# A change to a kernel

A Trainium2 kernel in Tile. Each change is traced through the code before it is run; then its result is given, and at the end why.

## The inputs

From the reference program:

~~~python
D_MODEL = 1024
BATCH = 1
SEQ = 512
DEPTH = 2
HEAD_DIM = 64
MIX_WIDTH = D_MODEL
ATT_Q_HEADS = (MIX_WIDTH // 2) // HEAD_DIM
ATT_KV_HEADS = 2
ATT_GROUP = ATT_Q_HEADS // ATT_KV_HEADS
ATT_WIDTH = ATT_Q_HEADS * HEAD_DIM
ATT_KV_WIDTH = ATT_KV_HEADS * HEAD_DIM
WINDOW = 128
BLOCK = 128
RWKV_HEADS = (MIX_WIDTH // 4) // HEAD_DIM
RWKV_WIDTH = RWKV_HEADS * HEAD_DIM
DECAY_LORA = 64
ICLR_LORA = 64
GATE_LORA = 128
RWKV_GN_EPS = 64e-5
CONV_WIDTH = MIX_WIDTH - ATT_WIDTH - RWKV_WIDTH
CONV_K = 3
ATT_PROJ_WIDTH = ATT_WIDTH + 2 * ATT_KV_WIDTH
RWKV_SIZES = (RWKV_WIDTH, RWKV_WIDTH, RWKV_WIDTH, DECAY_LORA, ICLR_LORA, GATE_LORA)
RWKV_PROJ_WIDTH = 3 * RWKV_WIDTH + DECAY_LORA + ICLR_LORA + GATE_LORA
CONV_PROJ_WIDTH = 3 * CONV_WIDTH
PROJ_WIDTH = ATT_PROJ_WIDTH + RWKV_PROJ_WIDTH + CONV_PROJ_WIDTH
D_FF = 2816
N_MOD = 9
EPS = 1e-6
DEPTH_2 = 1
DSA_PATTERNS = ((128, 1), (512, 4), (2048, 16))
DSA_GROUPS = 3
DSA_HEADS = 8
DSA_HEAD_DIM = 64
DSA_BLOCK = 128
def setup_inputs(seed=0):
    out = dict(first_inputs(seed))
    for name, value in second_inputs(seed + 1).items():
        if name != "x":
            out[name + "_2"] = value
    return out
def setup_inputs(seed=0):
    import zlib
    import numpy as np
    out = dict(_drawn_inputs(seed))
    spreads = {}
    factors = {'att_q_gain': 6.126,
     'att_k_gain': 6.606,
     'att_sinks': 3.67,
     'rwkv_w_w2': 8.0,
     'rwkv_a0': 3.192,
     'rwkv_a_w2': 3.246,
     'rwkv_gn_w': 3.021,
     'rwkv_gn_b': 8.0,
     'gdn_norm_w_2': 6.229,
     'w_up_a_2': 2.825}
    for name, (base, spread) in spreads.items():
        noise = np.random.default_rng([zlib.crc32(name.encode()), seed]).standard_normal(out[name].shape)
        drawn = base * np.exp(spread * noise) if base else spread * noise
        out[name] = jnp.asarray(drawn.astype(out[name].dtype))
    for name, factor in factors.items():
        out[name] = (out[name] * factor).astype(out[name].dtype)
    return out
~~~

## The kernel

This version passes the check below. Parts that the changes do not touch are left out, as marked.

~~~python
from contextlib import ExitStack
import numpy as np
import concourse.bass as bass
import concourse.tile as tile
from concourse import mybir
F32 = mybir.dt.float32
F32R = mybir.dt.float32r
ACT = mybir.ActivationFunctionType
ALU = mybir.AluOpType
PSUM = bass.MemoryType.PSUM
MUL, ADD, SUB, MAX, MIN = ALU.mult, ALU.add, ALU.subtract, ALU.max, ALU.min
D = 1024
T = 512
FF_PARTS = ((0, 8), (8, 7), (15, 7))
NEG = -1.0e30
DECAY_SCALE = float(np.exp(-0.5))
_PRM = {}
_n = 0
for _name, _w in (
    [
        (f"{v}{l}", w)
        for l in range(2)
# ... lines 23 to 30 left out
    _PRM[_name] = (_n, _w)
    _n += _w
NPRM = _n
_CST = {}
_n = 0
for _name, _w in (
    ("ones", 128), ("cols", 4), ("bones", 128), ("ident", 128), ("m_att", 256), ("m_gram", 128), ("m_16", 64),
    ("m_32", 64), ("eye16", 256), ("seg", 512), ("m_dsa", 256), ("m_d4", 128), ("m_d16", 128), ("eye64", 64),
    ("sel", 512), ("n_gram", 128),
):
    _CST[_name] = (_n, _w)
    _n += _w
NCST = _n
NCST1 = _CST["m_dsa"][0]
def _constants():
    f = np.float32
    o = {}
    p = np.arange(128)
    o["ident"] = np.eye(128)
    o["ones"] = np.ones((128, 128))
    o["bones"] = (p[:, None] // 64 == p[None, :] // 64)
    q, k = p[:, None], p[None, :]
    prev_a, cur = np.where(k > q, 0, NEG), np.where(k <= q, 0, NEG)
    o["m_att"] = np.concatenate([prev_a, cur], 1)
    o["m_dsa"] = np.concatenate([np.where(k >= q, 0, NEG), cur], 1)
    o["m_d4"] = cur
    o["m_d16"] = np.where((k <= q) & (k % 4 == q % 4), 0, NEG)
    s, t = (p % 64)[:, None], np.arange(64)[None, :]
    o["m_gram"] = np.concatenate([s < t, s <= t], 1)
    sb, tb = s // 16, t // 16
    o["n_gram"] = np.where(o["m_gram"], 0, NEG)
# ... lines 62 to 64 left out
    o["eye16"] = np.tile(np.eye(16).reshape(1, 256), (128, 1))
    o["seg"] = np.tile((np.arange(512) % 64 != 0)[None], (128, 1))
    sel = np.zeros((128, 4, 128))
# ... lines 68 to 76 left out
    o["cols"] = np.tile(np.array([[10 * np.log(2.0), 1.0, 0.0, 0.0]]), (128, 1))
    rope = np.stack([np.tile(cos.T, (2, 1)), np.tile(sin.T, (2, 1))], 1)
    return np.concatenate([np.asarray(o[n], f).reshape(128, w) for n, (_, w) in _CST.items()], 1), rope
def _fm(v):
    return np.ascontiguousarray(np.asarray(v).reshape(-1, 128).T)
def _blocks(w):
    k, f = w.shape
    return w.reshape(k // 128, 128, f // 128, 128).transpose(2, 1, 0, 3)
def _layout(i):
# ... lines 86 to 90 left out
    for l in range(2):
        for n in ("b_ada", "g_ffn1", "g_mix", "g_ffn2"):
            prm[f"{n}{l}"] = _fm(a[n][l])
        prm[f"qg{l}"] = np.tile(a["att_q_gain"][l], 2)[:, None]
        prm[f"kg{l}"] = np.tile(a["att_k_gain"][l], 2)[:, None]
        prm[f"sink{l}"] = np.tile(a["att_sinks"][l][None], (128, 1))
# ... lines 97 to 107 left out
    prm["gnw"] = np.tile(a["gdn_norm_w_2"][0], 2)[:, None]
# ... lines 109 to 119 left out
    att, rw, cv = np.arange(768), 768 + np.arange(1024), 1792 + np.arange(768)
    cols = np.concatenate([rw, 512 + np.arange(128), qperm, 640 + np.arange(128),
                           cv[256:384], cv[512:640], cv[384:512], cv[640:768], cv[0:256]])
    d["mix_in"] = np.stack([_blocks(a["w_mix_in"][l][:, cols]) for l in range(2)])
    rows = np.concatenate([qperm, 768 + np.arange(256)])
    d["mix_oa"] = np.stack([_blocks(a["w_mix_out"][l][rows]) for l in range(2)])
# ... lines 126 to 134 left out
    d["in_z"] = np.concatenate([_blocks(w[:, 4608:5120]), _blocks(w[:, 6656:7168])])
    d["in_gate"] = np.stack([_blocks(w[:, 7184:8208]), _blocks(w[:, 8208:9232])])
    d["up"] = np.stack([_blocks(a["w_up_a_2"][0]), _blocks(a["w_up_b_2"][0])], 2)
    d["out2"] = _blocks(a["w_out_2"][0])
    return {n: np.ascontiguousarray(v) for n, v in d.items()}
class _Arena:
    home = {}
    def __init__(self, pool=None, n=0, shape=None, dt=None, name=""):
        self.free_ = []
        self.own(*[pool.tile(shape, dt, tag=f"{name}{i}", name=f"{name}{i}") for i in range(n)])
    def own(self, *tiles):
        for t in tiles:
            _Arena.home[id(t)] = self
        self.free_.extend(tiles)
    def some(self, n):
        a = _Arena()
        a.own(*[self.get() for _ in range(n)])
        return a
    def get(self):
        return self.free_.pop(0)
    @staticmethod
    def put(*tiles):
        for t in tiles:
            _Arena.home[id(t)].free_.append(t)
class _Stream:
    def __init__(self, gen):
        self.gen, self.value, self.owed = gen, None, 0.0
    def _step(self):
        try:
            return next(self.gen)
        except StopIteration as e:
            self.gen, self.value = None, e.value
    def pieces(self, us):
        self.owed += us
        while self.gen and self.owed > 0:
            c = self._step()
            if c is None:
                self.owed = 0.0
                break
            self.owed -= c
            yield c
    def push(self, gen):
        old = self.gen
        def both():
            yield from gen
            return (yield from old) if old else None
        self.gen = both()
    def take(self, us):
        for _ in self.pieces(us):
            pass
    def until(self, done):
        while not done():
            assert self._step() is not None or done()
    def rest(self):
        while self.gen:
            c = self._step()
            assert c is not None or not self.gen
            yield c or 0.0
    def finish(self):
        for _ in self.rest():
            pass
        return self.value
def _c8(x):
    return x.rearrange("p (c s) -> p c s", s=64)
def _flat(x):
    return x.rearrange("p a b -> p (a b)")
class _Net:
    def __init__(self, ctx, tc, io):
        self.tc, self.nc, self.io = tc, tc.nc, io
        e = ctx.enter_context
        self.cp = e(tc.tile_pool(name="const", bufs=1))
        gp = e(tc.tile_pool(name="fixed", bufs=1))
        self.res = [gp.tile([128, T], F32, tag=f"res{k}", name=f"res{k}") for k in range(8)]
        self.H = _Arena(gp, 16, [128, T], F32R, "hn")
        self.G = _Arena(gp, 8, [128, T], F32, "g")
        self.S = _Arena(gp, 16, [128, 64], F32, "sm")
        self.wp = e(tc.tile_pool(name="w", bufs=WBUF))
        self.pd = e(tc.tile_pool(name="pd", bufs=2, space=PSUM))
        self.pr = e(tc.tile_pool(name="pr", bufs=3, space=PSUM))
        self.pa = e(tc.tile_pool(name="pa", bufs=2, space=PSUM))
        self.px = e(tc.tile_pool(name="px", bufs=1, space=PSUM))
        self.dp = e(tc.tile_pool(name="scratch", bufs=1, space=bass.MemoryType.DRAM))
        nc = self.nc
        self.prm = self.cp.tile([128, NPRM], F32, name="prm")
        self.cst = self.cp.tile([128, NCST1], F32, name="cst")
        nc.sync.dma_start(self.prm, io["prm"])
        n0 = _CST["bones"][0]
        nc.sync.dma_start(self.cst[:, :n0], io["cst"][:, :n0])
        self.ahead, self.primed, self.fill, self.behind = [], [], _Stream(None), False
        self.mod = [self.cp.tile([128, 72], F32, name=f"mod{l}") for l in range(2)]
    def P(self, name, j=None, n=1):
        o, w = _PRM[name]
        return self.prm[:, o:o + w] if j is None else self.prm[:, o + j:o + j + n]
    def C(self, name):
        o, w = _CST[name]
        return self.cst[:, o:o + w] if o < NCST1 else self.cst2[:, o - NCST1:o - NCST1 + w]
    def psum(self, kind):
        pool = {"d": self.pd, "r": self.pr, "a": self.pa, "x": self.px}[kind]
        return pool.tile([128, T], F32, tag=kind, name=f"p{kind}")
    def tt(self, o, a, b, op, eng=None):
        (eng or self.nc.vector).tensor_tensor(o, a, b, op=op)
    def ts(self, o, a, s0, s1, op0, op1=None, eng=None):
        e = eng or self.nc.vector
        if op1 is None:
            e.tensor_scalar(o, a, s0, None, op0=op0)
        else:
            e.tensor_scalar(o, a, s0, s1, op0=op0, op1=op1)
    def stt(self, o, a, s, b, op0, op1):
        self.nc.vector.scalar_tensor_tensor(o, a, s, b, op0=op0, op1=op1)
    def act(self, o, a, f, **kw):
        self.nc.scalar.activation(o, a, f, **kw)
    def mm(self, o, a, b, start=True, stop=True):
        ins = self.nc.tensor.matmul(o, a, b, start=start, stop=stop)
        if self.behind:
            self.behind = False
            self.pin(ins)
    def take(self, us):
        if us > 0 and self.fill.gen:
            self.behind = False
            self.fill.take(us)
            self.behind = PIN
    def split(self, x, A, eng=None, scale=1.0):
        h, l = A.get(), A.get()
        self.act(h, x, ACT.Copy, scale=scale)
        if scale == 1.0:
            self.tt(l, x, h.bitcast(F32), SUB, eng)
        else:
            self.stt(l, x, scale, h.bitcast(F32), MUL, SUB)
        return h, l
    def load(self, src, n, now=False, into=None):
        nc = self.nc
        if self.ahead and not now:
            return self.ahead.pop(0)
        raw = self.wp.tile([128, 1024], F32, tag="raw", name="raw", bufs=4)
        nc.sync.dma_start(raw[:, :n], src)
        if into:
            wh, wl = into
        else:
            wh = self.wp.tile([128, 1024], F32R, tag="wh", name="wh")
            wl = self.wp.tile([128, 1024], F32R, tag="wl", name="wl")
        nc.scalar.activation(wh[:, :n], raw[:, :n], ACT.Copy)
        nc.gpsimd.tensor_tensor(wl[:, :n], raw[:, :n], wh[:, :n].bitcast(F32), op=SUB)
        return wh, wl
    def mm3_(self, ps, w, xs, off=0, first=True, last=True):
        wh, wl = w
        n = len(xs)
        for k, (xh, xl) in enumerate(xs):
            c = slice(off + k * 128, off + k * 128 + 128)
            self.mm(ps, wh[:, c], xh, first and k == 0, False)
            self.mm(ps, wl[:, c], xh, False, False)
            self.mm(ps, wh[:, c], xl, False, last and k == n - 1)
            yield 0.65
    def mm3(self, *a, **kw):
        _Stream(self.mm3_(*a, **kw)).finish()
    def block_(self, src, xs, kind="d"):
        if self.primed:
            return self.primed.pop(0)
        w = self.load(_flat(src), len(xs) * 128)
        ps = self.psum(kind)
        yield from self.mm3_(ps, w, xs)
        return ps
    def block(self, *a, **kw):
        return _Stream(self.block_(*a, **kw)).finish()
    def log_exp(self):
        self.tables = self.nc.scalar.preload_act_table_set("natural_log_exp_and_others")
        self.pin(self.tables)
    def pin(self, ins):
        self.tc.keep_in_program_order(ins)
    def rsqrt(self, ss, scale, eps, A, floor=False, late=False, cols=slice(None)):
        tiles = A.get(), A.get(), A.get()
        v, y, u = (z[:, cols] for z in tiles)
        ss = ss[:, cols]
        ins = self.nc.vector.tensor_scalar(v, ss, scale, eps, op0=MUL, op1=MAX if floor else ADD)
        if late:
            self.pin(ins)
        with self.tc.issue_after(self.tables.ins):
            if floor:
                self.act(y, v, ACT.Ln, scale=float(2 ** 20))
                self.act(y, y, ACT.Exp, scale=-0.5, bias=self.C("cols")[:, 0:1])
            else:
                self.act(y, v, ACT.Ln)
                self.act(y, y, ACT.Exp, scale=-0.5)
        self.tt(u, y, v, MUL)
        self.tt(u, u, y, MUL)
        self.ts(u, u, -0.5, 1.5, MUL, ADD)
        self.tt(y, y, u, MUL)
        A.put(tiles[0], tiles[2])
        return tiles[1]
    def sums(self):
        nc, G = self.nc, self.G
        acc = None
        ps = self.psum("x")
# ... lines 327 to 342 left out
        nc, G, res = self.nc, self.G, self.res
        hv = (slice(0, T // 2), slice(T // 2, T))
        acc, sq = G.get(), G.get()
# ... lines 346 to 355 left out
        def piece(n, h):
            f, c = order[n], hv[h]
            last[f](h, c)
            if n == 0 and not done:
                return self.act(acc[:, c], res[f][:, c], ACT.Square)
            z = G.get()
            self.act(z[:, c], res[f][:, c], ACT.Square)
            if n == len(order) - 1:
                kept[h] = z
            else:
                self.tt(acc[:, c], acc[:, c], z[:, c], ADD)
                G.put(z)
        def total(h):
            ps = self.psum("xa"[h])
            self.mm(ps[:, hv[h]], self.C("ones"), acc[:, hv[h]], True, False)
            self.mm(ps[:, hv[h]], self.C("ones"), kept[h][:, hv[h]], False, True)
            G.put(kept[h])
            return self.rsqrt(ps, 1.0 / D, 1e-6, G, cols=hv[h])
# ... lines 374 to 376 left out
        n0 = max(1, len(order) // 3)
# ... lines 378 to 395 left out
        ps = [self.psum(kind) for _, kind in blocks]
# ... lines 397 to 422 left out
    def drop(self, pairs):
        for h, l in pairs:
            self.H.put(h, l)
    def ada(self, l, b, late=False):
        raw = self.early.tile([128, D], F32, tag="ada", name="ada", bufs=self.nada)
        self.nc.sync.dma_start(raw, self.io["w_ada"][l, b])
        ins = self.nc.vector.tensor_tensor_reduce(raw, raw, self.ca, 1.0, self.P(f"b_ada{l}", b), MUL, ADD, self.mod[l][:, b:b + 1])
        if late:
            self.pin(ins)
    def modulation(self, l, i, gname):
        g = self.cp.tile([128, 8], F32, name=f"gain{l}{i}")
        m = self.mod[l]
        self.stt(g, m[:, 24 * i + 8:24 * i + 16], 1.0, self.P(f"{gname}{l}"), ADD, MUL)
        return g, m[:, 24 * i:24 * i + 8]
    def gate(self, l, i, half):
        s = self.cp.tile([128, 8], F32, name=f"gate{l}{i}")
        self.ts(s, self.mod[l][:, 24 * i + 16:24 * i + 24], 1.0, half, ADD, MUL)
        return s
    def add_res(self, f, ps, s):
        self.stt(self.res[f], ps, s[:, f:f + 1], self.res[f], MUL, ADD)
    def ffn(self, l, n, hn, i, fill, turn):
        with self.tc.tile_pool(name=f"{n}{l}", bufs=1, reuse_waits="tile") as pool:
            A = _Arena(pool, 16, [128, T], F32R, "act")
            F = _Arena(pool, 4, [128, T], F32, "f")
# ... lines 447 to 473 left out
            for f in range(end, 8):
                w = [pool.tile([128, m * 128], F32R, name=f"last{f}{x}") for x in "hl"]
                last[f] = self.later(f, self.load(_flat(self.io[f"{n}_out{p}"][l, f]), m * 128, into=w), acts, s, "dr"[f % 2])
            return turn(last, list(range(end)))
    def later(self, f, w, xs, s, kind, off=0):
        def do(h, c):
            ps = self.psum(kind)
            self.mm3(ps[:, c], w, [(xh[:, c], xl[:, c]) for xh, xl in xs], off=off)
            if s is None:
                self.tt(self.res[f][:, c], self.res[f][:, c], ps[:, c], ADD)
            else:
                self.stt(self.res[f][:, c], ps[:, c], s[:, f:f + 1], self.res[f][:, c], MUL, ADD)
        return do
    def _diag(self, d):
        return bass.AP(d.tensor, d.offset, [[1040, 128], [64, 16], [1, 16]])
    def _full(self, d, u, h):
        return bass.AP(d.tensor, d.offset + (2 * u + h) * 33280, [[64, 64], [4160, 8], [1, 64]])
    def zero_scratch(self):
# ... lines 492 to 495 left out
        for i in range(2):
            for n in range(3):
                d = self.dp.tile([4 * 33280], F32, tag=f"scr{i}{n}", name=f"scr{i}{n}")
                if n:
                    for r in range(2):
                        nc.sync.dma_start(d[r * 65536:(r + 1) * 65536].rearrange("(p f) -> p f", p=128), z)
                    nc.sync.dma_start(d[131072:133120].rearrange("(p f) -> p f", p=128), z[:, :16])
                self.scr.append(d)
        self.G.put(z)
        n0 = _CST["bones"][0]
        nc.sync.dma_start(self.cst[:, n0:], self.io["cst"][:, n0:NCST1])
    def invert(self, ns, A, which, mix):
        nc = self.nc
        inv, lev = (INV, LEV) if mix else (INV2, LEV2)
        dn, dx, dxt = self.scr[3 * which:3 * which + 3]
        b3 = lambda z: z[:, :256].rearrange("p (i j) -> p i j", i=16)
        tl, tx, tm = A.get(), A.get(), A.get()
        lb, x, xt = b3(tl), b3(tx), tx[:, 256:512].rearrange("p (i j) -> p i j", i=16)
        hv = (slice(0, 64), slice(64, 128))
        for u in range(2):
            for h in range(2):
                nc.scalar.dma_start(self._full(dn, u, h), _c8(ns[u])[hv[h]])
        nc.scalar.dma_start(lb, self._diag(dn))
        nc.vector.tensor_copy(x, b3(self.C("eye16")))
        self.take(inv[0])
        for j in range(15):
            n, m = 15 - j, j + 1
            t3 = tm[:, :n * m].rearrange("p (i c) -> p i c", i=n)
            self.tt(t3, lb[:, j, j + 1:16].unsqueeze(2).to_broadcast([128, n, m]),
                    x[:, j, 0:m].unsqueeze(1).to_broadcast([128, n, m]), MUL)
            self.tt(x[:, j + 1:16, 0:m], x[:, j + 1:16, 0:m], t3, SUB)
            self.take(inv[1])
        nc.vector.tensor_copy(xt, x.rearrange("p i j -> p j i"))
        A.put(tl, tm)
        X, XT = [], []
        for src, scr, dst in ((x, dx, X), (xt, dxt, XT)):
            nc.scalar.dma_start(self._diag(scr), src)
            for u in range(2):
                f = A.get()
                for h in range(2):
                    nc.scalar.dma_start(_c8(f)[hv[h]], self._full(scr, u, h))
                dst.append(f)
        A.put(tx)
        self.take(inv[2])
        bm = lambda m: self.C(m).unsqueeze(1).to_broadcast([128, 8, 64])
        for n, mask in enumerate(("m_16", "m_32")):
            for u in range(2):
                if n == 0:
                    nm = A.get()
                    self.tt(_c8(nm), _c8(ns[u]), bm(mask), MUL, nc.gpsimd)
                else:
                    nm = ns[u]
                    self.tt(_c8(nm), _c8(nm), bm(mask), MUL, nc.gpsimd)
                z = A.get()
                nc.scalar.copy(z, self.quad8(nm, X[u]))
                A.put(nm)
                self.take(lev)
                if n == 0:
                    ps = self.quad8(XT[u], z)
                    self.tt(X[u], X[u], ps, SUB)
                    self.take(lev)
                ps = self.quad8(z, XT[u])
                self.tt(XT[u], XT[u], ps, SUB)
                A.put(z)
                self.take(lev)
        A.put(*X)
        return XT
    def quad8(self, a, b):
        ps = self.psum("r")
        p, a, b = _c8(ps), _c8(a), _c8(b)
        for c in range(8):
            for h in (slice(0, 64), slice(64, 128)):
                self.mm(p[h, c], a[h, c], b[h, c])
        return ps
    def trans8(self, a, kind="r"):
        ident = self.C("ident")
        ps = self.psum(kind)
        p, a = _c8(ps), _c8(a)
        for c in range(8):
            self.mm(p[64:128, c], a[64:128, c], ident[64:128, 64:128])
            self.nc.tensor.transpose(p[0:64, c], a[0:64, c], ident[0:64, 0:64])
        return ps
    def rwkv(self, l, hn, A):
        nc = self.nc
        one = self.cp.tile([128, 16], F32, name=f"rw{l}")
# ... lines 581 to 607 left out
        gd = mixed[7]
        gm = self.C("m_gram").rearrange("p (x s) -> p x s", x=2)
        hv = (slice(0, 64), slice(64, 128))
        take = self.take
        pairs = []
        for b in range(2):
            R, K, V = mixed[b], mixed[2 + b], mixed[4 + b]
# ... lines 615 to 620 left out
            self.act(einc, cl, ACT.Exp)
            self.act(einv, cl, ACT.Exp, scale=-1.0)
            A.put(lw, cl)
            self.ts(a, a, 0.5, 0.5, MUL, ADD)
            sq = A.get()
            self.act(sq, K, ACT.Square, scale=self.P(f"k_k{l}", b))
            ps = self.psum("r")
            self.mm(ps, self.C("bones"), sq)
            A.put(sq)
            rn = self.rsqrt(ps, 1.0, 1e-24, A, floor=True)
            take(PREP[1])
            kk, kf = A.get(), A.get()
            self.stt(kk, K, self.P(f"k_k{l}", b), rn, MUL, MUL)
            self.ts(kf, a, self.P(f"k_a{l}", b), ka1[:, b:b + 1], MUL, ADD)
            self.tt(K, K, kf, MUL)
            A.put(rn)
            self.stt(kf, R, self.P(f"r_k{l}", b), K, MUL, MUL)
            ps = self.psum("r")
            self.mm(ps, self.C("bones"), kf)
            A.put(kf)
            bon = A.get()
            self.tt(bon, V, ps, MUL)
            take(PREP[2])
            ei, kk3 = _c8(einc), _c8(kk)
            KR = [A.get(), A.get()]
# ... lines 646 to 693 left out
        XT = self.invert([d["N"] for d in pairs], A, l, True)
# ... lines 695 to 724 left out
        for b, d in enumerate(pairs):
# ... lines 726 to 728 left out
            for c in range(8):
                q, cc = c // 4, c % 4
                for h in hv:
                    if c:
                        self.mm(ps[h, c], _c8(d["S"])[h, c], d["KRv"][q][h, cc, 1], True, False)
                    self.mm(ps[h, c], _c8(d["U"])[h, c], _c8(d["Arb"])[h, c], not c, True)
            A.put(d["Arb"], d["S"], d["U"], d["einc"], *d["KR"])
            take(TAIL)
            y, sq = d["yp"], A.get()
            self.tt(y, y, pf, ADD)
            pm = self.psum("r")
            self.mm(pm, self.C("bones"), y)
            self.stt(y, pm, -1.0 / 64, y, MUL, ADD)
            self.act(sq, y, ACT.Square)
            take(TAIL)
            pv = self.psum("r")
            self.mm(pv, self.C("bones"), sq)
            rs = self.rsqrt(pv, 1.0 / 64, 64e-5, A)
            take(TAIL)
            self.stt(y, y, self.P(f"gn_w{l}", b), rs, MUL, MUL)
            self.stt(y, y, self.P(f"gn_b{l}", b), d["bon"], ADD, ADD)
            pg = self.psum("r")
            self.mm(pg, g2[:, b * 128:b * 128 + 128], gd)
            self.tt(y, y, pg, MUL)
            take(TAIL)
            A.put(sq, rs, d["bon"])
            out.append(y)
        A.put(gd, lora)
        return out
    def head_norm(self, ps, gain, A):
        nc = self.nc
        q, sq = A.get(), A.get()
        nc.scalar.copy(q, ps)
        self.act(sq, ps, ACT.Square)
        pss = self.psum("a")
        self.mm(pss, self.C("bones"), sq)
        A.put(sq)
        y = self.rsqrt(pss, 1.0 / 64, 1e-6, A)
        self.stt(q, q, gain, y, MUL, MUL)
        A.put(y)
        return q
    def attention_(self, l, hn, A):
        nc = self.nc
        qg = self.cp.tile([128, 1], F32, name=f"qgs{l}")
        self.ts(qg, self.P(f"qg{l}"), 0.125, None, MUL)
        blk = lambda b: self.block_(self.io["mix_in"][l, b], hn)
        ident = self.C("ident")
        kn = self.head_norm((yield from blk(8)), self.P(f"kg{l}"), A)
        yield 0.86
        qn = []
        for g in range(4):
            qn.append(self.head_norm((yield from blk(9 + g)), qg, A))
            yield 0.86
        vf, vt = A.get(), A.get()
        nc.scalar.copy(vf, (yield from blk(13)))
        ps = self.psum("a")
# ... lines 785 to 791 left out
    def scores(self, l, A, i, kv, kn, qn):
# ... lines 793 to 796 left out
        P = [A.get(), A.get()]
# ... lines 798 to 820 left out
        ident = self.C("ident")
# ... lines 822 to 856 left out
    def conv_(self, l, hn, A):
        nc = self.nc
        blk = lambda b: self.block_(self.io["mix_in"][l, b], hn)
        us = []
        for cc in range(2):
# ... lines 862 to 864 left out
            self.tt(cs, cs, h, MUL)
            w = lambda j: self.P(f"conv{l}", 2 * j + cc)
            self.ts(y, cs, w(2), None, MUL)
            self.stt(y[:, 1:], cs[:, :T - 1], w(1), y[:, 1:], MUL, ADD)
            self.stt(y[:, 2:], cs[:, :T - 2], w(0), y[:, 2:], MUL, ADD)
            A.put(cs)
            us.append(y)
        for cc in range(2):
            b = yield from blk(18 + cc)
            self.tt(us[cc], us[cc], b, MUL)
        return us
    def mix(self, l, hn, turn):
        with self.tc.tile_pool(name=f"mix{l}", bufs=1, reuse_waits="tile") as pool:
            A = _Arena(pool, NMIX, [128, T], F32, "m")
            tags = {id(t): f"m{i}" for i, t in enumerate(A.free_)}
            part = lambda: pool.tile([128, T], F32R, tag=tags[id(A.get())], name="part")
            g = [self.G.get() for _ in range(8)]
            A.own(*g)
            B = A.some(17)
            s = self.gate(l, 1, 1.0)
            def side():
                kn, qn, vt = yield from self.attention_(l, hn, B)
                dense = _Stream(self.conv_(l, hn, B))
                ya = yield from self.attend_(l, B, kn, qn, vt, dense)
                yield from dense.rest()
                yc = dense.value
                self.drop(hn)
                ys = [(self.H.get(), self.H.get()) for _ in range(4)]
                for i, y in enumerate(ya):
                    c = slice(i * 128, i * 128 + 128)
                    for q, (yh, yl) in enumerate(ys):
                        yq = y[:, q * 128:q * 128 + 128]
                        self.act(yh[:, c], yq, ACT.Copy)
                        self.tt(yl[:, c], yq, yh[:, c].bitcast(F32), SUB)
                ys += [self.split(y, self.H) for y in yc]
                B.put(*ya, *yc)
                for f in range(8):
                    ps = yield from self.block_(self.io["mix_oa"][l, f], ys)
                    self.add_res(f, ps, s)
                return ys
            self.fill = _Stream(side())
            yr = self.rwkv(l, hn, A)
            ys = self.fill.finish()
            self.fill = _Stream(None)
            self.drop(ys)
            A.put(*yr)
            assert len(A.free_) + len(B.free_) == NMIX + 8, (len(A.free_), len(B.free_))
            A.own(*B.free_)
            A.free_ = [t for t in A.free_ if not any(t is z for z in g) and not any(t is z for z in yr)]
            self.G.own(*[t for t in g if not any(t is z for z in yr)])
            yh = []
            for y in yr:
                h, lo = part(), part()
                self.act(h, y, ACT.Copy)
                self.tt(lo, y, h.bitcast(F32), SUB)
                yh.append((h, lo))
            last = {}
            for q in range(2):
                for r in range(2):
                    w = part(), part()
                    self.load(_flat(self.io["mix_ob"][l, q][:, 2 * r:2 * r + 2].rearrange("p f a b -> p f (a b)")), 512, into=w)
                    for f2 in range(2):
                        f = 4 * q + 2 * r + f2
                        last[f] = self.later(f, w, yh, s, "dr"[f % 2], off=256 * f2)
            out = turn(last, [])
            self.G.own(*[t for t in g if any(t is z for z in yr)])
            return out
    def gdn_gates(self, hn, A):
        ps = self.block(self.io["in_ba"], hn)
        be, x = A.get(), A.get()
        r0, r1 = slice(0, 8), slice(32, 40)
        prm = self.P("ad")
        self.act(be[r0], ps[r0], ACT.Tanh, scale=0.5)
        self.ts(be[r0], be[r0], 0.5, 0.5, MUL, ADD)
        self.act(x[r1], ps[r1], ACT.Identity, bias=prm[r1, 1:2])
        return be, x
    def gdn_decay(self, x, A):
# ... lines 942 to 944 left out
        G, e = A.get(), A.get()
# ... lines 946 to 950 left out
        na = self.cp.tile([128, 1], F32, name="na")
# ... lines 952 to 956 left out
    def gdn_conv_(self, b, hn, A):
        ps = yield from self.block_(self.io["in_gdn"][b], hn)
        y, th = A.get(), A.get()
        w = lambda j: self.P("conv2", 12 * j + b)
        self.act(y, ps, ACT.Copy, scale=w(3))
        for s in (1, 2, 3):
            self.stt(y[:, s:], ps[:, :T - s], w(3 - s), y[:, s:], MUL, ADD)
        self.act(th, y, ACT.Tanh, scale=0.5)
        self.stt(y, th, 1.0, y, ADD, MUL)
        A.put(th)
        return y
    def l2(self, y, f, A, kind):
        sq = A.get()
        self.act(sq, y, ACT.Square, scale=0.5)
        ps = self.psum(kind)
        self.mm(ps, self.C("bones"), sq)
        A.put(sq)
        rn = self.rsqrt(ps, 1.0, 1e-6, A)
        self.stt(y, y, 0.5 * f, rn, MUL, MUL)
        A.put(rn)
    def diag8(self, bc, out, A):
        t = A.get()
        self.tt(_c8(t), _c8(bc), self.C("eye64").unsqueeze(1).to_broadcast([128, 8, 64]), MUL)
        self.nc.vector.tensor_reduce(out, _c8(t), op=ADD, axis=mybir.AxisListType.X)
        A.put(t)
    def gdn_proj_(self, p, hn, A):
        q = yield from self.gdn_conv_(p, hn, A)
        k = yield from self.gdn_conv_(4 + p, hn, A)
        v = yield from self.gdn_conv_(8 + p, hn, A)
        return q, k, v
    def gdn_prep_(self, p, qkv, be, G, A, kind):
        nc = self.nc
        hv = (slice(0, 64), slice(64, 128))
        gm = self.C("n_gram").rearrange("p (x s) -> p x s", x=2)
        sel = self.C("sel").rearrange("p (q m) -> p q m", q=4)
        bc8 = lambda col, w=64: col.unsqueeze(2).to_broadcast([128, 8, w])
        q, k, v = qkv
# ... lines 994 to 997 left out
        col = self.cp.tile([128, 32], F32, name=f"gcol{p}")
        gc, bcol, ekl = col[:, 0:8], col[:, 8:16], col[:, 16:24]
        ps = self.psum(kind)
# ... lines 1001 to 1006 left out
        ps = self.psum(kind)
# ... lines 1008 to 1020 left out
        KQ = [A.get(), A.get()]
# ... lines 1022 to 1045 left out
        ps = self.trans8(k, kind)
# ... lines 1047 to 1049 left out
        ps = self.trans8(v, kind)
# ... lines 1051 to 1054 left out
    def gdn(self, half, pairs, A, O):
# ... lines 1056 to 1058 left out
        XT = self.invert([d["N"] for d in pairs], A, half, False)
# ... lines 1060 to 1089 left out
        for u, d in enumerate(pairs):
# ... lines 1091 to 1093 left out
            for c in range(8):
                for h in hv:
                    if c:
                        self.mm(ps[h, c], _c8(d["S"])[h, c], _c8(d["qe"])[h, c], True, False)
                    self.mm(ps[h, c], _c8(d["U"])[h, c], _c8(d["At"])[h, c], c == 0, True)
            A.put(d["S"], d["qe"], d["U"], d["At"])
            take(TAIL2)
            y, sq = O.get(), A.get()
            nc.scalar.copy(y, pf)
            self.act(sq, pf, ACT.Square)
            self.log_exp()
            pv = self.psum("r")
            self.mm(pv, self.C("bones"), sq)
            A.put(sq)
            rs = self.rsqrt(pv, 1.0 / 64, 1e-6, A)
            self.stt(y, y, self.P("gnw"), rs, MUL, MUL)
            A.put(rs)
            take(TAIL2)
            out.append(y)
        return out
    def dsa_v_(self, half, hn, A, kinds):
        out = []
        for g in range(3):
            ps = [self.psum(kind) for kind in kinds]
            for kk in range(2):
                wh, wl = self.load(_flat(self.io["in_v"][g, half, kk]), 1024)
# ... lines 1120 to 1162 left out
    def probs(self, P, g, b):
        if g:
            return P[1 + g][:, b * 128:b * 128 + 128]
        return P[b // 2].rearrange("p (b k) -> p b k", b=2)[:, b % 2, 0 if b else 128:256]
    def dsa(self, p, qk, V, A, O):
        nc = self.nc
        take = self.take
        ident = self.C("ident")
# ... lines 1171 to 1174 left out
        for h in range(2):
            hs = slice(64 * h, 64 * h + 64)
            P = [A.get() for _ in range(4)]
# ... lines 1178 to 1198 left out
        own, oth = v(72), v(104)
        M = st[:, 136:152].rearrange("p (x b h) -> p x b h", x=2, b=4)
# ... lines 1201 to 1207 left out
        def tiles(h):
            for g in range(3):
                for b in range(4):
                    yield g, b, self.probs(Ps[h], g, b)
# ... lines 1212 to 1229 left out
        ps = self.psum("a")
# ... lines 1231 to 1288 left out
    def twice_silu(self, ps, A):
        th, y = A.get(), A.get()
        self.act(th, ps, ACT.Tanh, scale=0.5)
        self.stt(y, th, 1.0, ps, ADD, MUL)
        A.put(th)
        return y
    def block2(self, hn):
        nc, io = self.nc, self.io
        xd = self.dp.tile([128, 8 * T], F32, tag="xd", name="xd").rearrange("p (k t) -> p k t", k=8)
        for k in range(8):
            nc.sync.dma_start(xd[:, k], self.res[k])
        with self.tc.tile_pool(name="b2", bufs=1, reuse_waits="tile") as pool:
            A = _Arena(pool, NB2, [128, T], F32, "b")
            g8 = [self.G.get() for _ in range(8)]
            A.own(*g8)
            A.own(*self.res)
            cos, sin = A.get(), A.get()
            nc.sync.dma_start(cos, io["rope"][:, 0])
            nc.sync.dma_start(sin, io["rope"][:, 1])
            self.rope = cos, sin
            self.cst2 = pool.tile([128, NCST - NCST1], F32, name="cst2")
            nc.sync.dma_start(self.cst2, io["cst"][:, NCST1:])
            self.sm2 = [self.cp.tile([128, 184], F32, name=f"st{i}") for i in range(2)]
            O, B = A.some(8), A.some(NFILL)
            be, x = self.gdn_gates(hn, O)
            R, gates = {}, [None] * 16
            def z_(name, i, b):
                z = self.twice_silu((yield from self.block_(io["in_z"][b], hn)), B)
                o = R[name][i]
                self.stt(o, o, 0.5, z, MUL, MUL)
                B.put(z)
            def gate_(f, j):
                t = gates[2 * f + j] = B.get()
                self.act(t, (yield from self.block_(io["in_gate"][j, f], hn)), ACT.Tanh, scale=0.5)
            room = lambda n: (lambda: len(B.free_) >= n)
            have = lambda *ks: (lambda: all(k in R for k in ks))
            tasks = [("V0", self.dsa_v_(0, hn, B, "dx"), room(7))]
            tasks += [("qk0", self.dsa_qk_(0, hn, B), room(10))]
# ... lines 1327 to 1334 left out
            def dense():
                while tasks:
                    n = next((n for n, t in enumerate(tasks) if t[2]()), None)
                    if n is None:
                        yield None
                        continue
                    name, gen, _ = tasks.pop(n)
                    R[name] = yield from gen
            def side():
                D = _Stream(dense())
                yield from D.pieces(VFIRST)
                proj = []
                for p in (2, 3):
                    proj.append((yield from self.gdn_proj_(p, hn, B)))
                self.log_exp()
                for p in (2, 3):
                    prep = _Stream(self.gdn_prep_(p, proj[p - 2], be, G, B, "a"))
                    for c in prep.rest():
                        yield c
                        if c != 0.65:
                            yield from D.pieces(c)
                    R[f"prep{p}"] = prep.value
                while D.gen:
                    c = D._step()
                    if D.gen:
                        yield c
# ... lines 1361 to 1363 left out
            G = self.gdn_decay(x, O)
# ... lines 1365 to 1422 left out
    def store(self, tiles):
        for k in range(8):
            self.nc.sync.dma_start(self.io["out"][:, k], tiles[k])
    def start(self):
        nc, io = self.nc, self.io
# ... lines 1428 to 1431 left out
        ps = self.sums()
        gain = self.cp.tile([128, 8], F32, name="gain00")
        m, g = self.mod[0], self.P("g_ffn10")
        hn = []
        def columns(k):
            self.ada(0, k)
            self.ada(0, 8 + k)
            if k < 3:
                self.ahead.append(self.load(_flat(io["ffn1_in"][0, k // 2, k % 2]), 1024, True))
            self.stt(gain[:, k:k + 1], m[:, 8 + k:9 + k], 1.0, g[:, k:k + 1], ADD, MUL)
# ... lines 1442 to 1454 left out
    def run(self, stage="all"):
        io = self.io
        with self.tc.tile_pool(name="early", bufs=1, reuse_waits="tile") as pool:
            self.ca = pool.tile([128, D], F32, name="ca")
            self.nada = 10
            with self.tc.tile_pool(name="start", bufs=1, reuse_waits="tile") as self.early:
# ... lines 1461 to 1471 left out
                    def turn(last, done):
                        return self.turn(last, done, *self.modulation(l, 1, "g_mix"), [(io["mix_in"][l, b], k) for b, k in ((7, "d"), (6, "d"), (2, "r"))])
                elif i == 1:
                    def turn(last, done):
                        return self.turn(last, done, *self.modulation(l, 2, "g_ffn2"), [(io["ffn2_in"][l, x // 2, x % 2], "dr"[x % 2]) for x in range(3)])
                elif l == 0:
                    def turn(last, done):
                        return self.turn(last, done, *self.modulation(1, 0, "g_ffn1"), [(io["ffn1_in"][1, x // 2, x % 2], "dr"[x % 2]) for x in range(3)])
                else:
                    def turn(last, done):
                        return self.turn(last, done, self.P("norm2"), None, [(io["in_ba"], "d"), (io["in_gdn"][0], "d"), (io["in_gdn"][4], "r")])
                name = ("ffn1", "mix", "ffn2")[i]
                if stage == f"{name}_{l}":
                    def turn(last, done):
                        for do in last.values():
                            for h in range(2):
                                do(h, slice(256 * h, 256 * h + 256))
                        self.store(self.res)
# ... lines 1490 to 1496 left out
NMIX = 38
WBUF = 4
NLAST = 2
TURN = 3
NB2 = 38
PREP = (3.3, 3.3, 3.3, 2)
INV = (10, 0.7, 6)
LEV = 2.6
CHAIN = 1.0
TAIL = 1.4
DENSE = 0.7
PIN = False
# ... lines 1509 to 1513 left out
VFIRST = 20
DSA = (2.6, 2, 2.6, 1.3)
NFILL = 26
NDSA = 13
NGDN = 11
def build(tc, io, stage="all"):
    with ExitStack() as ctx:
        _Net(ctx, tc, io).run(stage)
def kernel(**inputs):
# ... lines 1523 to 1527 left out
    io = {n[3:-5]: nc.dram_tensor(n, v.shape, mybir.dt.from_np(v.dtype), kind="ExternalInput").ap() for n, v in arrays.items()}
    io["out"] = nc.dram_tensor("out_0_dram", (128, 8, T), F32, kind="ExternalOutput").ap()
# ... lines 1530 to 1535 left out
~~~

## The check

Each version is built for the chip and then run in the instruction-level simulator with its race detector on. The run must end, and the outputs must be finite and agree with the reference within bounds. A version can fail by a data race, a semaphore race, a deadlock, NaN or inf, wrong values, a read of memory that it has not written, or a refusal by the build. The simulator fills memory that was never written with NaN and refuses most reads of bytes that still belong to an earlier tile. Tile gives a tile its slot at its first write; tiles of one tag take their slots in the order in which the code first writes them, while other ready work may be reordered; a deadlock over slots is found when the kernel is built.

## Change 1, to the kernel above

~~~diff
--- before.py
+++ after.py
@@ -34,9 +34,9 @@
 _CST = {}
 _n = 0
 for _name, _w in (
-    ("ones", 128), ("cols", 4), ("bones", 128), ("ident", 128), ("m_att", 256), ("m_gram", 128), ("m_16", 64),
+    ("ones", 128), ("cols", 4), ("ident", 128), ("m_att", 256), ("m_gram", 128), ("m_16", 64),
     ("m_32", 64), ("eye16", 256), ("seg", 512), ("m_dsa", 256), ("m_d4", 128), ("m_d16", 128), ("eye64", 64),
-    ("sel", 512), ("n_gram", 128),
+    ("sel", 512), ("n_gram", 128), ("bones", 128),
 ):
     _CST[_name] = (_n, _w)
     _n += _w
@@ -138,10 +138,14 @@
     d["out2"] = _blocks(a["w_out_2"][0])
     return {n: np.ascontiguousarray(v) for n, v in d.items()}
 class _Arena:
-    home = {}
+    home, make, parts = {}, {}, []
     def __init__(self, pool=None, n=0, shape=None, dt=None, name=""):
         self.free_ = []
-        self.own(*[pool.tile(shape, dt, tag=f"{name}{i}", name=f"{name}{i}") for i in range(n)])
+        for i in range(n):
+            m = lambda dt, i=i: pool.tile(shape, dt, tag=f"{name}{i}", name=f"{name}{i}")
+            t = m(dt)
+            _Arena.make[id(t)] = m, dt
+            self.own(t)
     def own(self, *tiles):
         for t in tiles:
             _Arena.home[id(t)] = self
@@ -153,8 +157,23 @@
     def get(self):
         return self.free_.pop(0)
     @staticmethod
+    def place(t):
+        return _Arena.make[id(t)][0]
+    def part(self):
+        t = self.get()
+        m, dt = _Arena.make[id(t)]
+        p = m(F32R)
+        _Arena.home[id(p)], _Arena.make[id(p)] = _Arena.home[id(t)], (m, dt)
+        _Arena.parts.append(p)
+        return p
+    @staticmethod
     def put(*tiles):
         for t in tiles:
+            if any(t is p for p in _Arena.parts):
+                _Arena.parts = [p for p in _Arena.parts if p is not t]
+                h, (m, dt) = _Arena.home[id(t)], _Arena.make[id(t)]
+                t = m(dt)
+                _Arena.home[id(t)], _Arena.make[id(t)] = h, (m, dt)
             _Arena.home[id(t)].free_.append(t)
 class _Stream:
     def __init__(self, gen):
@@ -203,8 +222,8 @@
         self.tc, self.nc, self.io = tc, tc.nc, io
         e = ctx.enter_context
         self.cp = e(tc.tile_pool(name="const", bufs=1))
-        gp = e(tc.tile_pool(name="fixed", bufs=1))
-        self.res = [gp.tile([128, T], F32, tag=f"res{k}", name=f"res{k}") for k in range(8)]
+        gp = e(tc.tile_pool(name="fixed", bufs=1, reuse_waits="tile"))
+        self.res = _Arena(gp, 8, [128, T], F32, "res").free_
         self.H = _Arena(gp, 16, [128, T], F32R, "hn")
         self.G = _Arena(gp, 8, [128, T], F32, "g")
         self.S = _Arena(gp, 16, [128, 64], F32, "sm")
@@ -218,7 +237,7 @@
         self.prm = self.cp.tile([128, NPRM], F32, name="prm")
         self.cst = self.cp.tile([128, NCST1], F32, name="cst")
         nc.sync.dma_start(self.prm, io["prm"])
-        n0 = _CST["bones"][0]
+        n0 = _CST["ident"][0]
         nc.sync.dma_start(self.cst[:, :n0], io["cst"][:, :n0])
         self.ahead, self.primed, self.fill, self.behind = [], [], _Stream(None), False
         self.mod = [self.cp.tile([128, 72], F32, name=f"mod{l}") for l in range(2)]
@@ -295,6 +314,15 @@
         return ps
     def block(self, *a, **kw):
         return _Stream(self.block_(*a, **kw)).finish()
+    def heads(self, x, kind, A):
+        ps = self.psum(kind)
+        h, l = A.part(), A.part()
+        self.act(h, x, ACT.Copy)
+        self.tt(l, x, h.bitcast(F32), SUB)
+        self.mm(ps, self.bones, h, True, False)
+        self.mm(ps, self.bones, l, False, True)
+        A.put(h, l)
+        return ps
     def log_exp(self):
         self.tables = self.nc.scalar.preload_act_table_set("natural_log_exp_and_others")
         self.pin(self.tables)
@@ -502,8 +530,14 @@
                     nc.sync.dma_start(d[131072:133120].rearrange("(p f) -> p f", p=128), z[:, :16])
                 self.scr.append(d)
         self.G.put(z)
-        n0 = _CST["bones"][0]
+        n0 = _CST["ident"][0]
         nc.sync.dma_start(self.cst[:, n0:], self.io["cst"][:, n0:NCST1])
+        self.bones = self.cp.tile([128, 128], F32R, name="bones")
+        t = self.G.get()
+        o, w = _CST["bones"]
+        nc.sync.dma_start(t[:, :w], self.io["cst"][:, o:o + w])
+        self.act(self.bones, t[:, :w], ACT.Copy)
+        self.G.put(t)
     def invert(self, ns, A, which, mix):
         nc = self.nc
         inv, lev = (INV, LEV) if mix else (INV2, LEV2)
@@ -624,8 +658,7 @@
             self.ts(a, a, 0.5, 0.5, MUL, ADD)
             sq = A.get()
             self.act(sq, K, ACT.Square, scale=self.P(f"k_k{l}", b))
-            ps = self.psum("r")
-            self.mm(ps, self.C("bones"), sq)
+            ps = self.heads(sq, "r", A)
             A.put(sq)
             rn = self.rsqrt(ps, 1.0, 1e-24, A, floor=True)
             take(PREP[1])
@@ -635,8 +668,7 @@
             self.tt(K, K, kf, MUL)
             A.put(rn)
             self.stt(kf, R, self.P(f"r_k{l}", b), K, MUL, MUL)
-            ps = self.psum("r")
-            self.mm(ps, self.C("bones"), kf)
+            ps = self.heads(kf, "r", A)
             A.put(kf)
             bon = A.get()
             self.tt(bon, V, ps, MUL)
@@ -736,13 +768,11 @@
             take(TAIL)
             y, sq = d["yp"], A.get()
             self.tt(y, y, pf, ADD)
-            pm = self.psum("r")
-            self.mm(pm, self.C("bones"), y)
+            pm = self.heads(y, "r", A)
             self.stt(y, pm, -1.0 / 64, y, MUL, ADD)
             self.act(sq, y, ACT.Square)
             take(TAIL)
-            pv = self.psum("r")
-            self.mm(pv, self.C("bones"), sq)
+            pv = self.heads(sq, "r", A)
             rs = self.rsqrt(pv, 1.0 / 64, 64e-5, A)
             take(TAIL)
             self.stt(y, y, self.P(f"gn_w{l}", b), rs, MUL, MUL)
@@ -760,8 +790,7 @@
         q, sq = A.get(), A.get()
         nc.scalar.copy(q, ps)
         self.act(sq, ps, ACT.Square)
-        pss = self.psum("a")
-        self.mm(pss, self.C("bones"), sq)
+        pss = self.heads(sq, "a", A)
         A.put(sq)
         y = self.rsqrt(pss, 1.0 / 64, 1e-6, A)
         self.stt(q, q, gain, y, MUL, MUL)
@@ -876,10 +905,9 @@
     def mix(self, l, hn, turn):
         with self.tc.tile_pool(name=f"mix{l}", bufs=1, reuse_waits="tile") as pool:
             A = _Arena(pool, NMIX, [128, T], F32, "m")
-            tags = {id(t): f"m{i}" for i, t in enumerate(A.free_)}
-            part = lambda: pool.tile([128, T], F32R, tag=tags[id(A.get())], name="part")
             g = [self.G.get() for _ in range(8)]
             A.own(*g)
+            g = [_Arena.place(t) for t in g]
             B = A.some(17)
             s = self.gate(l, 1, 1.0)
             def side():
@@ -910,18 +938,19 @@
             A.put(*yr)
             assert len(A.free_) + len(B.free_) == NMIX + 8, (len(A.free_), len(B.free_))
             A.own(*B.free_)
-            A.free_ = [t for t in A.free_ if not any(t is z for z in g) and not any(t is z for z in yr)]
+            g = [t for t in A.free_ if _Arena.place(t) in g]
+            A.free_ = [t for t in A.free_ if not any(t is z for z in g + yr)]
             self.G.own(*[t for t in g if not any(t is z for z in yr)])
             yh = []
             for y in yr:
-                h, lo = part(), part()
+                h, lo = A.part(), A.part()
                 self.act(h, y, ACT.Copy)
                 self.tt(lo, y, h.bitcast(F32), SUB)
                 yh.append((h, lo))
             last = {}
             for q in range(2):
                 for r in range(2):
-                    w = part(), part()
+                    w = A.part(), A.part()
                     self.load(_flat(self.io["mix_ob"][l, q][:, 2 * r:2 * r + 2].rearrange("p f a b -> p f (a b)")), 512, into=w)
                     for f2 in range(2):
                         f = 4 * q + 2 * r + f2
@@ -968,8 +997,7 @@
     def l2(self, y, f, A, kind):
         sq = A.get()
         self.act(sq, y, ACT.Square, scale=0.5)
-        ps = self.psum(kind)
-        self.mm(ps, self.C("bones"), sq)
+        ps = self.heads(sq, kind, A)
         A.put(sq)
         rn = self.rsqrt(ps, 1.0, 1e-6, A)
         self.stt(y, y, 0.5 * f, rn, MUL, MUL)
@@ -1102,8 +1130,7 @@
             nc.scalar.copy(y, pf)
             self.act(sq, pf, ACT.Square)
             self.log_exp()
-            pv = self.psum("r")
-            self.mm(pv, self.C("bones"), sq)
+            pv = self.heads(sq, "r", A)
             A.put(sq)
             rs = self.rsqrt(pv, 1.0 / 64, 1e-6, A)
             self.stt(y, y, self.P("gnw"), rs, MUL, MUL)
@@ -1306,8 +1333,9 @@
             nc.sync.dma_start(cos, io["rope"][:, 0])
             nc.sync.dma_start(sin, io["rope"][:, 1])
             self.rope = cos, sin
-            self.cst2 = pool.tile([128, NCST - NCST1], F32, name="cst2")
-            nc.sync.dma_start(self.cst2, io["cst"][:, NCST1:])
+            n = _CST["bones"][0]
+            self.cst2 = pool.tile([128, n - NCST1], F32, name="cst2")
+            nc.sync.dma_start(self.cst2, io["cst"][:, NCST1:n])
             self.sm2 = [self.cp.tile([128, 184], F32, name=f"st{i}") for i in range(2)]
             O, B = A.some(8), A.some(NFILL)
             be, x = self.gdn_gates(hn, O)
~~~

### Trace

1. The diff, in order.
 - `_CST`: `bones` moves from offset 132 to the end, after `n_gram`.
 - `_Arena`: gains `make` and `parts`; `place`, `part` and a longer `put` create new tiles on the same tag.
 - `fixed` pool: gains `reuse_waits="tile"`, and `res` becomes an arena's list.
 - Constant DMA splits: now at `ident`.
 - `heads`: new; one PSUM tile, two F32R parts, two matmuls.
 - `zero_scratch`: makes `self.bones` in F32R from a G tile.
 - Eight call sites (rwkv four, `head_norm`, `l2`, `gdn` tail, each formerly `C("bones")`) now call `heads`.
 - `mix`: uses `A.part` and finds G tiles through `place`.
 - `block2`: sizes `cst2` up to `bones`.

2. Offsets. `ones` is 0..127, `cols` 128..131, `ident` starts at 132. The first DMA covers `[:, :132]`, as before, and the second `[:, 132:NCST1]`. NCST1 was 1668 and is now 132+128+256+128+64+64+256+512 = 1540. `_constants` concatenates in `_CST` order, so the DRAM array follows. `cst2` is n − 1540 with widths 256+128+128+64+512+128 = 1216 columns, the same as before, so `sel` and `n_gram` stay inside it. `bones` lies at DRAM columns 2756..2883. A remaining `C("bones")` would slice past `cst2`; none is printed after the change, and the omitted lines cannot be judged.

3. Space. `cst` loses 128×4 = 512 bytes per partition and `self.bones` adds 512. Parts have the shape and element size of the tile whose tag they take. Growth is nil.

4. Who writes `self.bones` before the first read? `nc.sync.dma_start(t[:, :w], ...)` fills 128 columns of a G tile, and `self.act(self.bones, t[:, :w], ACT.Copy)` reads exactly those and writes all 128×128. `t` returns only after the Copy is traced. The call place of `zero_scratch` is left out, but the same function loads `ident` and the masks that every mixer needs, so it precedes the mixers that call `heads`. Values 0 and 1 survive F32R.

5. Operand legality in `heads`. Stationary `self.bones` [128,128] F32R, moving `h` and `l` [128,512] F32R, output [128,512] fp32, one 2 KiB bank. The same pairing of F32R with F32R is used by `mm3_`. `h` is produced by ScalarE and `l` by VectorE with an F32R output, as in `split`. `h.bitcast(F32)` subtracts the rounded value, so h + l carries nearly the full mantissa. The flags are start then no start over one bank; the Trainium skill's PSUM page has the first matmul clear the bits and overwrite, the next add. The sums agree with the fp32 matmul to a tiny error.

6. Run `part` and `put` by hand. Free list [m5, m6, ...]: `part` pops m5, reads (m, F32), makes p on tag m5 in F32R, copies the home and records p. The second part takes m6. After both matmuls `A.put(h, l)`: each is in `parts`, is removed, and a new F32 tile on its own tag (m5 or m6) is made, with home and make set, and appended. The lambda binds `i=i`; `name`, `shape` and `pool` belong to that one `__init__` call. The list length is unchanged.

7. Could a reused Python id misdirect `home` or `make`? Every tile put through `_Arena` sets both entries at creation, tiles on a free list or in use stay alive, and a stale id is overwritten by the new owner. Identity tests on `parts` use live objects. It closes.

8. Does anyone still hold the replaced tile? Only tiles popped from a free list are replaced. In `mix`, the old list `g` would hold stale objects; hence `g = [_Arena.place(t) for t in g]`, and afterwards `g = [t for t in A.free_ if _Arena.place(t) in g]`. The assert that 46 tiles are free precedes it, after `A.put(*yr)` and with `A.own(*B.free_)`, so all eight places are found, as current objects. `yr` elements are ordinary tiles and stay the same objects.

9. In `block2` the `res` tiles join A and can be remade. `xd` is stored from them first, and `_Arena(...).free_` gave them `make` entries. Later direct uses of `self.res` or `g8` would be stale; those lines are left out. Since A hands out those tiles, a direct use would already clash with arena contents.

10. Does the arena run dry, giving a pop from an empty list? `head_norm`: before, peak q + three of `rsqrt` = 4; now q, sq, h, l = 4. `l2`: sq+2 = 3, against `rsqrt` 3. rwkv norm: 3 against 3. The `kf` sum: kk, kf, h, l = 4, against kk, kf, rn = 3 earlier; directly afterwards kk, bon and two `KR` are 4. Tail: sq+2, against sq+3 in `rsqrt`. `gdn` tail: 3 against 3. No peak rises, and `heads` contains no `take`, so nothing interleaves.

11. Slots. Each arena tag has one slot. The F32R part's first write waits for every accessor of the older tile, and the new F32 tile's first write waits for every accessor of the part, the matmul that reads it included. All these come earlier in the traced order, and tiles of one tag take slots in that order, so no edge runs backwards. A tile made and discarded unwritten never takes a slot. PSUM counts per kind are unchanged: `heads` takes one tile where one was taken, written after the split, and tile order within "r" or "a" is that of the code.

12. Could a fresh tile expose a partial write that used to find old bytes? The printed users write before reading: `invert` writes `lb`, `x` and `t3` ranges first, `quad8` fills both halves for all eight c, and the convolution writes the full `y` first. `be` and `x` in `gdn_gates` come from O, taken before any part exists in `block2`, and were fresh in the old code as well. `gdn_decay`, `dsa` and `scores` are partly left out.

13. Neighbours. In the tail, `self.stt(y, pm, ...)` overwrites `y` after Copy and SUB read it; Tile orders that. `self.log_exp()` precedes `heads`, and Copy is in every activation set by the Trainium skill's ScalarE page, so it forces no reload. In `l2`, `sq` is released after both readers.

14. Forecast. The riskiest access is a stale handle to a G tile after its tag was remade inside `mix`; `g = [t for t in A.free_ if _Arena.place(t) in g]` renews it. The remaining risk lies in omitted users of partly written tiles or of `C("bones")`. The printed lines point to a pass.

Verdict before the run: it passes the check (chance of passing: 80 in 100).

### Result

The version passed the check.

## Why change 1 passed

A near version deadlocked:

~~~text
DeadlockException: Deadlock detected!
Tile g5_3253 (needed by I-3255, InstActivation from kernel.py::261) is waiting for a slot of tag 'g5' (without tag= or offset=, a tile's tag is its name) of pool 'fixed' (bufs=1); all of that tag's slots are held by g5_90.
Tile m19_5153 (needed by I-5157, InstActivation from kernel.py::291) is waiting for a slot of tag 'm19' (without tag= or offset=, a tile's tag is its name) of pool 'mix0' (bufs=1); all of that tag's slots are held by m19_2950.
[cut]
~~~

From that version to this one:

~~~diff
--- before.py
+++ after.py
@@ -157,4 +157,7 @@
     def get(self):
         return self.free_.pop(0)
+    @staticmethod
+    def place(t):
+        return _Arena.make[id(t)][0]
     def part(self):
         t = self.get()
@@ -220,5 +223,5 @@
         e = ctx.enter_context
         self.cp = e(tc.tile_pool(name="const", bufs=1))
-        gp = e(tc.tile_pool(name="fixed", bufs=1))
+        gp = e(tc.tile_pool(name="fixed", bufs=1, reuse_waits="tile"))
         self.res = _Arena(gp, 8, [128, T], F32, "res").free_
         self.H = _Arena(gp, 16, [128, T], F32R, "hn")
@@ -905,4 +908,5 @@
             g = [self.G.get() for _ in range(8)]
             A.own(*g)
+            g = [_Arena.place(t) for t in g]
             B = A.some(17)
             s = self.gate(l, 1, 1.0)
@@ -935,5 +939,6 @@
             assert len(A.free_) + len(B.free_) == NMIX + 8, (len(A.free_), len(B.free_))
             A.own(*B.free_)
-            A.free_ = [t for t in A.free_ if not any(t is z for z in g) and not any(t is z for z in yr)]
+            g = [t for t in A.free_ if _Arena.place(t) in g]
+            A.free_ = [t for t in A.free_ if not any(t is z for z in g + yr)]
             self.G.own(*[t for t in g if not any(t is z for z in yr)])
             yh = []
~~~

The weakest place is the return of the eight G tiles at the end of `mix`. `A.own(*g)` puts them where `heads` can take them as parts, and `put` then makes a new tile object on the same tag. `A.part()` for the output weights comes later.

The near version kept the old objects in `g`. Its `any(t is z for z in g)` missed a remade tile and left it in `A.free_`, while `self.G.own` handed the old object back to G for later use. A tile frees its slot only after all its accessors. So a part or a remade tile traced inside `mix` waits for an old tile whose last access is traced later. That fits the message: `g5_3253` needs the only slot of `g5`, held by `g5_90`. The `m19` wait is likely a consequence; the list is cut.

Here `g = [_Arena.place(t) for t in g]` keeps each tile's maker, which survives every remake. `g = [t for t in A.free_ if _Arena.place(t) in g]` then picks the current objects. The rule of one held slot comes from the message and `bufs=1`; the stale handle comes from the code. The pool's new `reuse_waits="tile"` differs too, and its share was not run separately.

On a chip. No chip run of this version is shown, and a pass in the simulator leaves that open.

The trace in hindsight. Step 8 decided it: it saw that "the old list `g` would hold stale objects" and quoted both lines that renew them. The near version's deadlock bears this out.

Step 1 is false in "Eight call sites": the diff prints seven, four in `rwkv` and one each in `head_norm`, `l2` and the `gdn` tail. It is also false that `place` creates a new tile: `place` only returns the stored maker, and `part` and `put` call it. The offsets 1540, 1216 and 2756..2883, the 46 tiles and the arena peaks recount correctly.

Steps 2, 4, 9 and 12 rested partly on left-out lines. The pass settles for the checker that no harmful use of `C("bones")`, stale `self.res` or `g8`, or unwritten part of a remade tile remains. Step 11 did not examine the new `reuse_waits`.

To carry over. When a change lets a lent tile be replaced by a new object on its one-slot tag, check every list that outlives the loan. An identity test against old objects hands back a stale tile whose later use holds the slot.
